# A change to a kernel

A Trainium2 kernel in Tile for eight cores. Each change is traced through the code before it is run; then its result is given, and at the end why.

## The inputs

From the reference program:

~~~python
D_MODEL = 1024
BATCH = 1
SEQ = 256
DEPTH = 1
N_META = 16
LEAD = 128
N_PAD = LEAD - N_META
M_HEADS = 4
M_HEAD_DIM = D_MODEL // M_HEADS
M_INNER = M_HEADS * M_HEAD_DIM
CONV_W = 4
CHUNK = 64
F_BIAS_LO = 3.0
F_BIAS_HI = 6.0
A_HEADS = 8
A_HEAD_DIM = D_MODEL // (2 * A_HEADS)
A_VDIM = 2 * A_HEAD_DIM
A_INNER = A_HEADS * A_VDIM
Q_BLOCK = 128
N_EXPERTS = 16
N_GROUPS = 4
EXPERTS_PER_GROUP = N_EXPERTS // N_GROUPS
TOP_K = 2
D_EXPERT = D_MODEL
DN_ALPHA = (2 * DEPTH) ** 0.25
DN_BETA = (8 * DEPTH) ** -0.25
LN_EPS = 1e-5
NEG = -1e30
SPLITS = (M_INNER, M_INNER, M_HEADS, M_HEADS, A_INNER, A_INNER, A_INNER, D_MODEL, D_MODEL)
D_IN = 7176
kernel_name = 'hybrid_mlstm_diffattn_groupmoe_block'
~~~

The reference program's inputs, by name, type and shape, before any split over the cores:

~~~text
x: bfloat16 [1, 256, 1024]
meta_tokens: bfloat16 [16, 1024]
ln_in_g: bfloat16 [1024]
ln_in_b: bfloat16 [1024]
w_in: bfloat16 [1, 1024, 7176]
conv_w: bfloat16 [1, 4, 1024]
conv_b: bfloat16 [1, 1024]
wq_m: bfloat16 [1, 4, 256, 256]
wk_m: bfloat16 [1, 4, 256, 256]
wv_m: bfloat16 [1, 4, 256, 256]
b_i: bfloat16 [1, 4]
b_f: bfloat16 [1, 4]
m_norm_g: bfloat16 [1, 1024]
lam_q1: bfloat16 [1, 64]
lam_k1: bfloat16 [1, 64]
lam_q2: bfloat16 [1, 64]
lam_k2: bfloat16 [1, 64]
a_norm_g: bfloat16 [1, 128]
w_branch_m: bfloat16 [1, 1024, 1024]
w_branch_a: bfloat16 [1, 1024, 1024]
w_out: bfloat16 [1, 1024, 1024]
ln1_g: bfloat16 [1, 1024]
ln1_b: bfloat16 [1, 1024]
ln2_g: bfloat16 [1, 1024]
ln2_b: bfloat16 [1, 1024]
w_router: bfloat16 [1024, 16]
router_bias: bfloat16 [16]
w_gate_e: bfloat16 [1, 16, 1024, 1024]
w_up_e: bfloat16 [1, 16, 1024, 1024]
w_down_e: bfloat16 [1, 16, 1024, 1024]
~~~

## The kernel

This version passes the check below. Parts that the changes do not touch are left out, as marked.

~~~python
import concourse.bass as bass
from concourse import mybir
BF, H, F = mybir.dt.bfloat16, mybir.dt.float16, mybir.dt.float32
AF = mybir.ActivationFunctionType
OP = mybir.AluOpType
AX = mybir.AxisListType
CORES = ("core_a", "core_b", "hbm")
HEADS = ("core_a", "core_b")
G8 = [list(range(8))]
ALPHA = 2.0 ** 0.25
EPS = 1e-5
CAP = 64
LAM0 = 0.8 - 0.6
NEG = -1e30
DEPTH = 4
HOLD = {18: "ya", 19: "ym", 24: "part", 29: "h1", 33: "ws"}
def input_shard_spec():
    return {
        "conv_w": (None, None, HEADS),
        "conv_b": (None, HEADS),
        "wq_m": (None, HEADS, None, None),
        "wk_m": (None, HEADS, None, None),
# ... lines 23 to 33 left out
def kernel(tc, ins, outs):
    nc = tc.nc
    pid = nc.partition_id()
    V, S, T, P, Y = nc.vector, nc.scalar, nc.tensor, nc.gpsimd, nc.sync
    TOK = ((0, 0, 16), (1, 16, 128), (2, 144, 128))
    with tc.sbuf_pool(name="sb", bufs=1) as sb, tc.psum_pool(name="ps", bufs=8) as ps, tc.manual_schedule():
        def bank(name, dt=F):
            return ps.tile([128, 512] if dt == F else [128, 1024], dt, name=name, tag="bank")
        def tl(name, shape, dt=F, tag=None):
            return sb.tile([128, *shape], dt, name=name, tag=tag or name)
        def warm(n, width=128):
            wb = bank("wb")
            for _ in range(n):
                T.matmul(wb[:, :width], lhsT=ones16[:, :128], rhs=ones16[:, :width], start=True, stop=True)
        sync = mybir.DependencyInfo(mybir.DependencyClass.Sync, mybir.DependencyReason.DATA)
        def after(inst, dep):
            tc.add_manual_dep(inst.ins, dep.ins.name, sync, reason="load order")
        win = ins["w_in"][0]
        def wload(name, n, start):
            t = tl(name, [8, n], BF, tag=name)
            Y.dma_start(out=t[:], in_=win[:, bass.ds(start, n)].rearrange("(k p) n -> p k n", p=128))
            return t
        ones16 = tl("ones16", [272], H)
        V.memset(ones16[:], 1.0)
        prow = sb.tile([16, 128], BF, name="prow")
        prow2 = sb.tile([16, 128], BF, name="prow2")
        V.memset(prow2[:], 0.0)
        xt = tl("xt", [2, 1024], BF, tag="xt")
        x3 = ins["x"][0].rearrange("(t p) d -> p t d", p=128)
        for c in range(2):
            Y.dma_start(out=xt[:, 0, c * 512 : c * 512 + 512], in_=x3[:, 0, c * 512 : c * 512 + 512])
        Y.dma_start(out=xt[:, 1], in_=x3[:, 1])
        S.preload_act_table_set("natural_log_exp_and_others")
        xme = tl("xme", [128], BF)
        S.dma_start(out=xme[:], in_=ins["meta_tokens"].rearrange("i (k d) -> (i k) d", k=8))
        S.dma_start(out=prow[0:8], in_=ins["ln_in_g"][:].rearrange("(k p) -> k p", p=128))
        S.dma_start(out=prow[8:16], in_=ins["ln_in_b"][:].rearrange("(k p) -> k p", p=128))
        I32 = mybir.dt.int32
        iof, io8, io32 = tl("iof", [128], H), tl("io8", [128], H), tl("io32", [128], H)
        pin, pii, pcl = tl("pin", [1], I32), tl("pii", [2], I32), tl("pcl", [3])
        kw = dict(allow_small_or_imprecise_dtypes=True)
        P.iota(pin[:], [[0, 1]], base=0, channel_multiplier=1)
        P.iota(iof[:], [[1, 128]], base=0, channel_multiplier=0, **kw)
        P.iota(io8[:], [[1, 16], [0, 8]], base=0, channel_multiplier=0, **kw)
        P.iota(io32[:], [[0, 4], [1, 32]], base=0, channel_multiplier=0, **kw)
        io4 = sb.tile([4, 128], H, name="io4")
        P.iota(io4[:], [[1, 4], [0, 32]], base=0, channel_multiplier=0, **kw)
        V.tensor_scalar(pii[:, 0:1], pin[:], 3, None, OP.logical_shift_right)
        V.tensor_scalar(pii[:, 1:2], pin[:], 31, None, OP.bitwise_and)
        V.tensor_copy(out=pcl[:, 0:1], in_=pin[:])
        V.tensor_copy(out=pcl[:, 1:3], in_=pii[:])
        id16t, tri = tl("id16", [128], H), tl("tri", [272], H)
        id16 = id16t[:]
        V.tensor_scalar(id16, iof[:], pcl[:, 0:1], None, OP.is_equal)
        a48s = tl("a48s", [256])
        V.tensor_scalar(a48s[:, 128:256], io8[:], pcl[:, 1:2], 0.125, OP.is_equal, OP.mult)
        idb = tl("idb", [128], BF)
        V.tensor_copy(out=idb[:], in_=id16)
        m3 = tl("m3", [384], BF)
        maskt = tl("maskt", [128], BF)
        maskd = maskt[:]
        iota1 = tl("iota1", [CAP], H)
        sel4 = sb.tile([4, 128], BF, name="sel4")
        P.dma_start(out=prow2[0:8], in_=ins["conv_w"][0].rearrange("t (j p) -> (t j) p", p=128))
# ... lines 98 to 109 left out
        def hload(name):
            t = tl(name, [2, 256], BF)
            Y.dma_start(out=t[:], in_=ins[name][0, 0].rearrange("(i p) e -> p i e", p=128))
            return t
# ... lines 114 to 125 left out
        def chunk(out, in_):
            d = Y.dma_start(out=out, in_=in_)
            n = len(chunks)
            if n in HOLD:
                held[HOLD[n]] = d
            if len(chunks) >= DEPTH:
                after(d, chunks[-DEPTH])
            chunks.append(d)
# ... lines 134 to 137 left out
        for c0, n in ((0, 512), (512, 256), (768, 256)):
            ks = 1024 // n
            for k in range(0, 8, ks):
                for e in range(2):
                    chunk(
                        we["w_down_e"][e][:, k : k + ks, c0 : c0 + n],
                        ins["w_down_e"][0, e, k * 128 : (k + ks) * 128, c0 : c0 + n].rearrange(
                            "(k p) n -> p k n", p=128
                        ),
                    )
        epst = tl("epst", [1])
        V.memset(epst[:], EPS)
        epsr = sb.tile([1, 131], F, name="epsr")
        V.memset(epsr[:, 0:128], 1.0)
        V.memset(epsr[:, 128:129], 0.0)
        V.memset(epsr[:, 129:130], EPS)
        V.memset(epsr[:, 130:131], 0.0)
        mh = tl("mh", [4])
        V.memset(mh[:], -0.5)
        zer = tl("zer", [272])
        zt = tl("zt", [3, 2])
        V.memset(zt[:], 0.0)
        nb2 = tl("nb2", [3, 2])
        V.memset(nb2[:], 0.0)
        xm = tl("xm", [2, 275], H)
        V.memset(xm[:, :, 0:3], 0.0)
        vm = tl("vm", [3, 257], H)
        V.memset(vm[:, :, 256:257], 1.0)
        sel = tl("sel", [1024], BF)
        def prsqrt(out, var, n, scale=1.0):
            ve = tl(out.tensor.name + "_ve", [4])
            V.tensor_scalar(ve[:, :n], var, scale, EPS, OP.mult, OP.add)
            P.tensor_tensor(out, ve[:, :n], mh[:, :n], OP.pow)
        def arsqrt(out, var):
            S.activation(out, var, AF.Ln, bias=epst[:])
            S.activation(out, out, AF.Exp, scale=-0.5)
        bif = sb.tile([1, 2], BF, name="bif")
        cbrow = sb.tile([1, 256], BF, name="cbrow")
        ea = tl("ea", [8, 256], H, tag="ea")
        em = tl("em", [8, 256], H, tag="em")
        comb = tl("comb", [2, 16])
        xn = tl("xn", [2, 1024], H, tag="xn")
        xnm = tl("xnm", [128], H)
        st = tl("st", [2, 6])
        mv = tl("mv", [2])
        rs0 = tl("rs0", [1])
        warm(44)
        for c in range(2):
            V.bn_stats(st[:, c], xt[:, 0, c * 512 : c * 512 + 512])
        V.bn_aggr(mv[:], st[:].rearrange("p c s -> p (c s)"))
        prsqrt(rs0[:], mv[:, 1:2], 1)
        P.dma_start(out=bif[:, 0:1], in_=ins["b_i"][:, :])
        P.dma_start(out=bif[:, 1:2], in_=ins["b_f"][:, :])
        P.dma_start(out=cbrow[:], in_=ins["conv_b"][:, :])
        mgb, mgc = tl("mgb", [2], BF), tl("mgc", [2])
        P.dma_start(out=mgb[:], in_=ins["m_norm_g"][0].rearrange("(p j) -> p j", j=2))
        lamt = sb.tile([1, 4, 64], BF, name="lamt")
        for n, nm in enumerate(["lam_q1", "lam_k1", "lam_q2", "lam_k2"]):
            P.dma_start(out=lamt[:, n], in_=ins[nm][:, :])
        sx = tl("sx", [2])
        S.activation(xn[:, 1], xt[:, 1], AF.Identity, accum_out=sx[:, 0:1])
        S.activation(xn[:, 1], xt[:, 1], AF.Square, accum_out=sx[:, 1:2])
        ms6, ms2 = tl("ms6", [6]), tl("ms2", [2])
        V.bn_stats(ms6[:], xme[:])
        V.bn_aggr(ms2[:], ms6[:])
        V.scalar_tensor_tensor(ms2[:, 1:2], ms2[:, 0:1], ms2[:, 0:1], ms2[:, 1:2], OP.mult, OP.add)
        pps = bank("pps", H)
        ppsb = pps[:].bitcast(BF)
        T.transpose(ppsb[:, :16], prow[:], idb[:16, :16])
        mp = bank("mp")
        T.matmul(mp[:, :2], lhsT=a48s[:, 128:256], rhs=ms2[:], start=True, stop=True)
        pcol = tl("pcol", [32])
        V.tensor_scalar(xn[:, 0], xt[:, 0], mv[:, 0:1], rs0[:], OP.subtract, OP.mult)
        m1x, nv1, rs1, mrs = tl("m1x", [2]), tl("nv1", [1]), tl("rs1", [1]), tl("mrs", [1])
        V.tensor_scalar(m1x[:], sx[:], 1.0 / 1024, None, OP.mult)
        V.scalar_tensor_tensor(nv1[:], m1x[:, 0:1], m1x[:, 0:1], m1x[:, 1:2], OP.mult, OP.subtract)
        V.tensor_copy(out=pcol[:, 0:16], in_=ppsb[:, :16])
        mm2, mvv = tl("mm2", [2]), tl("mvv", [1])
        V.tensor_copy(out=mm2[:], in_=mp[:, :2])
        V.scalar_tensor_tensor(mvv[:], mm2[:, 0:1], mm2[:, 0:1], mm2[:, 1:2], OP.mult, OP.subtract)
        tps = [[bank(f"tp{k}", H) for k in range(4)], [bank(f"tq{k}", H) for k in range(2)]]
        hT = tl("hT", [8, 272], H)
        def hslot(k, t):
            n = 4 if t else 2
            return tps[t][k // n][:, (k % n) * 128 : (k % n) * 128 + 128]
        def evac(eng, k, t):
            dst = hT[:, k, 16 + t * 128 : 144 + t * 128]
            if eng is S:
                S.activation(dst, hslot(k, t), AF.Identity, bias=pcol[:, 8 + k : 9 + k], scale=pcol[:, k : k + 1])
            else:
                V.tensor_scalar(dst, hslot(k, t), pcol[:, k : k + 1], pcol[:, 8 + k : 9 + k], OP.mult, OP.add)
        for k in (0, 4, 1, 5, 2, 6, 3, 7):
            T.transpose(hslot(k, 0), xn[:, 0, k * 128 : k * 128 + 128], id16)
        warm(20)
        T.transpose(ppsb[:, 16:32], prow2[:], idb[:16, :16])
        S.activation(rs1[:], nv1[:], AF.Ln, bias=epst[:], scale=-1.0)
        S.activation(rs1[:], rs1[:], AF.Exp, scale=-0.5)
        S.activation(mrs[:], mvv[:], AF.Ln, bias=epst[:], scale=-1.0)
        S.activation(mrs[:], mrs[:], AF.Exp, scale=-0.5)
        evac(V, 0, 0)
        V.tensor_scalar(xn[:, 1], xt[:, 1], m1x[:, 0:1], rs1[:], OP.subtract, OP.mult)
        for k in (1, 2, 3):
            evac(V, k, 0)
        V.tensor_scalar(xnm[:], xme[:], mm2[:, 0:1], mrs[:], OP.subtract, OP.mult)
        for k in (4, 5, 6, 7):
            evac(S, k, 0)
        for k in (4, 5, 6, 7, 0, 1, 2, 3):
            T.transpose(hslot(k, 1), xn[:, 1, k * 128 : k * 128 + 128], id16)
        warm(6)
        mt = bank("mt", H)
        T.transpose(mt[:, :128], xnm[:], id16)
        warm(18)
        V.tensor_copy(out=pcol[:, 16:32], in_=ppsb[:, 16:32])
        for k in (0, 1, 2, 3):
            evac(V, k, 1)
        for k in (4, 5, 6, 7):
            evac(S, k, 1)
        mtv = mt[:, :128].rearrange("p (i k) -> p k i", k=8)
        hm = tl("hm", [8, 16])
        V.tensor_tensor(hm[:], mtv, pcol[:, 0:8].unsqueeze(2).to_broadcast([128, 8, 16]), OP.mult)
        V.tensor_tensor(hT[:, :, 0:16], hm[:], pcol[:, 8:16].unsqueeze(2).to_broadcast([128, 8, 16]), OP.add)
        V.memset(zer[:], 0.0)
        V.memset(sel[:], 0.0)
        V.tensor_scalar(tri[:, 0:128], iof[:], pcl[:, 0:1], None, OP.is_ge)
        V.memset(tri[:, 128:272], 1.0)
        V.tensor_scalar(maskd, iof[:], pcl[:, 0:1], NEG, OP.is_gt, OP.mult)
        V.memset(m3[:, 0:128], NEG)
        V.tensor_scalar(m3[:, 128:256], iof[:], pcl[:, 0:1], NEG, OP.is_lt, OP.mult)
        V.memset(m3[:, 256:384], 0.0)
        V.tensor_scalar(a48s[:, 0:128], io32[:], pcl[:, 2:3], 0.25, OP.is_equal, OP.mult)
        V.tensor_scalar(sel4[:], io4[:], pcl[:4, 0:1], None, OP.is_equal)
        V.tensor_scalar(iota1[:], iof[:, :CAP], 1.0, None, OP.add)
        cc1 = tc.collective(replica_groups=G8, shared_outs=[ea[:].rearrange("p k f -> p (k f)"), em[:]], sems=2)
        cc = cc1.__enter__()
        V.tensor_copy(
            out=wva[:, :, 128:130],
            in_=w8[:].rearrange("p k (g h) -> p k g h", g=2)[:, :, :, bass.ds(head, 1)].rearrange("p k g h -> p k (g h)"),
        )
        P.tensor_copy(out=mgc[:], in_=mgb[:])
        hTo = tl("hTo", [8, 128], H)
        P.tensor_copy(out=hTo[:], in_=hT[:, :, bass.ds(half * 128 + 16, 128)])
        wr = tl("wr", [8, 16], BF)
        P.dma_start(out=wr[:].rearrange("p (k j) n -> p k (j n)", j=2), in_=ins["w_router"][:, :].rearrange("(k p j) n -> p k (j n)", p=128, j=2))
        rb = sb.tile([32, 16], BF, name="rb")
        P.dma_start(out=rb[:], in_=ins["router_bias"][:].unsqueeze(0).to_broadcast([32, 16]))
        lnrow = sb.tile([4, 4, 256], BF, name="lnrow")
        for n, nm in enumerate(["ln1_g", "ln1_b", "ln2_g", "ln2_b"]):
            src = ins[nm]
            src = src[:] if len(src.shape) == 1 else src[0]
            P.dma_start(out=lnrow[:, n], in_=src.rearrange("(q f) -> q f", q=4))
        lnp = tl("lnp", [4, 256], BF, tag="wo")
        s4a = tl("s4a", [8, 256], H, tag="xt")
        tok = tl("tok", [2, 1024], H, tag="xn")
        xps = []
        for j in range(2):
            xp = bank("xp")
            for k in range(8):
                T.matmul(xp[:, :272], lhsT=wxm[:, k, j * 128 : j * 128 + 128], rhs=hT[:, k], start=k == 0, stop=k == 7)
            (V.tensor_copy if j else S.copy)(out=xm[:, j, 3:275], in_=xp[:, :272])
        va = tl("va", [3, 128], H)
        for t, o, n in TOK:
            vp = bank("vp")
            for k in range(8):
                T.matmul(vp[:n, :130], lhsT=hT[:, k, o : o + n], rhs=wva[:, k], start=k == 0, stop=k == 7, skip_group_check=True)
                if k == 0:
                    T.matmul(
                        vp[:n, 128:130], lhsT=ones16[0:1, :n], rhs=bif[:], start=False, stop=False, skip_group_check=True
                    )
            V.tensor_copy(out=zt[:n, t], in_=vp[:n, 128:130])
            if t == 2:
                zabs, zmin = tl("zabs", [3]), tl("zmin", [3])
                V.scalar_tensor_tensor(zabs[:], zt[:, :, 1], -1.0, zt[:, :, 1], OP.mult, OP.min)
                V.tensor_scalar(zmin[:], zt[:, :, 1], 0.0, None, OP.min)
                ez, lz = tl("ez", [3]), tl("lz", [3])
                S.activation(ez[:], zabs[:], AF.Exp)
                S.activation(lz[:], ez[:], AF.Ln, bias=1.0)
            S.copy(out=va[:n, t], in_=vp[:n, :128])
        gates = tl("gates", [2, 3])
        V.tensor_copy(out=gates[:, 0], in_=zt[:, :, 0])
        V.tensor_tensor(gates[:, 1], lz[:], zmin[:], OP.subtract)
        ghl = tl("ghl", [2, 2, 3], H)
        V.tensor_copy(out=ghl[:, 0], in_=gates[:])
        V.tensor_tensor(ghl[:, 1], gates[:], ghl[:, 0], OP.subtract)
        dw = tl("dw", [8, 128], BF)
        for n in range(8):
            V.tensor_scalar(dw[:, n], idb[:], pcol[:, 16 + n : 17 + n], None, OP.mult)
        S.preload_act_table_set("exp_and_others")
        kap = bank("kap")
        for k in range(8):
            T.matmul(kap[:, :272], lhsT=wka[:, k], rhs=hT[:, k], start=k == 0, stop=k == 7)
        qaT = tl("qaT", [256], H)
        kaT = tl("kaT", [272], H)
        V.tensor_copy(out=kaT[:], in_=kap[:, :272])
        gbc = bank("gbc")
        gcol = bank("gcol")
        first = True
        for t, o, n in TOK:
            for z in range(2):
                T.matmul(
                    gbc[:, o:272], lhsT=ghl[:n, z, 1, t : t + 1].to_broadcast([n, 128]), rhs=tri[:n, 0 : 272 - o],
                    start=first, stop=False, skip_group_check=True,
                )
                first = False
                T.matmul(
                    gbc[:, o : o + n], lhsT=ghl[:n, z, 0, t : t + 1].to_broadcast([n, 128]), rhs=id16[:n, :n],
                    start=False, stop=t == 2 and z == 1, skip_group_check=True,
                )
        for t, o, n in TOK:
            for t2, o2, n2 in TOK[: t + 1]:
                lt = tri[:n2, 0:n] if t2 == t else tri[:n2, 128 : 128 + n]
                T.matmul(gcol[:n, 2 * t : 2 * t + 2], lhsT=lt, rhs=ghl[:n2, :, 1, t2], start=t2 == 0, stop=t2 == t)
        nbc = tl("nbc", [272])
        V.tensor_tensor_scan(nbc[:], gbc[:, :272], zer[:], 0.0, OP.max, OP.add)
        V.tensor_copy(out=nb2[:16, 0], in_=gcol[:16, 0:2])
        V.tensor_copy(out=nb2[:, 1:3].rearrange("p a b -> p (a b)"), in_=gcol[:, 2:6])
        nB = tl("nB", [3])
        V.tensor_tensor(nB[:], nb2[:, :, 0], nb2[:, :, 1], OP.add)
        Gc = tl("Gc", [3])
        V.tensor_tensor(Gc[:], nB[:], gates[:, 0], OP.add)
        nown = tl("nown", [128])
        V.tensor_copy(out=nown[:], in_=nbc[:, bass.ds(half * 128 + 16, 128)])
        earg = tl("earg", [2, 128])
        V.tensor_tensor(
            earg[:],
            m3[:, bass.ds(half * 128, 256)].rearrange("p (a b) -> p a b", a=2),
            nown[:].unsqueeze(1).to_broadcast([128, 2, 128]),
            OP.subtract,
        )
        lp, lsum = sb.tile([1, 2, 64], F, name="lp"), sb.tile([1, 2], F, name="lsum")
        lex, nl1, nlam = sb.tile([1, 2], F, name="lex"), sb.tile([1, 1], F, name="nl1"), tl("nlam", [1])
        for z in range(2):
            V.tensor_tensor_reduce(lp[:, z], lamt[:, 2 * z], lamt[:, 2 * z + 1], 1.0, 0.0, OP.mult, OP.add, lsum[:, z : z + 1])
        ET = tl("ET", [3, 128])
        qap = bank("qap")
        for k in range(8):
            T.matmul(qap[:, :256], lhsT=wqa[:, k], rhs=hT[:, k, 16:272], start=k == 0, stop=k == 7)
        S.mul(qaT[:], qap[:, :256], 0.125)
        S.activation(ET[:16, 0], nown[:16], AF.Exp, bias=Gc[:16, 0:1], scale=-1.0)
        S.activation(ET[:, 1], earg[:, 1], AF.Exp, bias=Gc[:, 1:2])
        S.activation(ET[:, 2], earg[:, 0], AF.Exp, bias=Gc[:, 2:3])
        S.activation(lex[:], lsum[:], AF.Exp)
        V.scalar_tensor_tensor(nl1[:], lex[:, 1:2], -LAM0, lex[:, 0:1], OP.add, OP.subtract)
        xc = tl("xc", [2, 272], H)
        cps = []
        def conv(j):
            cp = bank("cp")
            for tap in range(4):
                T.matmul(cp[:, :272], lhsT=dw[:, tap * 2 + j], rhs=xm[:, j, tap : tap + 272], start=tap == 0, stop=False)
            T.matmul(cp[:, :272], lhsT=cbrow[:, j * 128 : j * 128 + 128], rhs=ones16[0:1, :], start=False, stop=True)
            th = tl(f"th{j}", [272])
            S.activation(th[:], cp[:, :272], AF.Tanh, scale=0.5)
            cps.append((cp, th))
        def silu(j):
            cp, th = cps[j]
            V.scalar_tensor_tensor(xc[:, j], th[:], 1.0, cp[:, :272], OP.add, OP.mult)
        att, sss = [], []
        def scores(t):
            L = 144 + 128 * t
            nm, ax, sm = tl(f"nm{t}", [2]), tl(f"ax{t}", [2, 272], H), tl(f"sm{t}", [2])
            for z in range(2):
                s_ = bank("s_")
                T.matmul(
                    s_[:, :L], lhsT=qaT[z * 64 : z * 64 + 64, t * 128 : t * 128 + 128], rhs=kaT[z * 64 : z * 64 + 64, :L],
                    start=True, stop=False, skip_group_check=True,
                )
                T.matmul(s_[:, L - 128 : L], lhsT=idb[:], rhs=maskd, start=False, stop=True, skip_group_check=True)
                V.tensor_reduce(nm[:, z : z + 1], s_[:, :L], AX.X, OP.max, negate=True)
                sss.append(s_)
            att.append((ax, sm, nm))
        def exps(t):
            L = 144 + 128 * t
            ax, sm, nm = att[t]
            for z in range(2):
                S.activation(ax[:, z, :L], sss[2 * t + z][:, :L], AF.Exp, bias=nm[:, z : z + 1], accum_out=sm[:, z : z + 1])
        conv(0)
        scores(0)
# ... lines 414 to 420 left out
        V.tensor_copy(out=xco[:], in_=xc[:, :, bass.ds(half * 128 + 16, 128)])
        scores(1)
        V.tensor_copy(out=nlam[:], in_=nlp[:, 0:1])
# ... lines 424 to 444 left out
        def diag(t):
            rc = tl(f"rc{t}", [2])
            V.reciprocal(rc[:], att[t][1][:])
            dg = tl(f"dg{t}", [2, 128], H)
            V.tensor_scalar(dg[:, 0], id16, rc[:, 0:1], None, OP.mult)
            V.tensor_scalar(dg[:, 1], id16, rc[:, 1:2], nlam[:], OP.mult, OP.mult)
            dgs.append(dg)
# ... lines 452 to 467 left out
        def attend(t):
            o_ = bank("o_")
            for kt, o, n in TOK[: t + 2]:
                T.matmul(o_[:, :128], lhsT=ats[t][:n, kt], rhs=va[:n, kt], start=kt == 0, stop=kt == t + 1)
            S.activation(oa[:], o_[:, :128], AF.Square, accum_out=osq[:, t : t + 1])
            V.tensor_copy(out=orow[:, t], in_=o_[:, :128])
            ors = tl(f"ors{t}", [1])
            prsqrt(ors[:], osq[:, t : t + 1], 1, scale=1.0 / 128)
            ops.append(ors)
        sp = bank("sp")
# ... lines 478 to 481 left out
        WT = tl("WT", [3, 128], H)
# ... lines 483 to 491 left out
        weights_t(1)
        V.tensor_tensor_reduce(junk[:], nown[:], id16, 1.0, 0.0, OP.mult, OP.add, ncol[:])
        V.tensor_copy(out=nBo[:], in_=nB[:, bass.ds(half + 1, 1)])
        np_ = bank("num")
        for t, o, n in TOK:
            T.matmul(np_[:, :257], lhsT=WT[:n, t], rhs=vm[:n, t], start=t == 0, stop=t == 2)
        attend(0)
        S.activation(emn[:], ncol[:], AF.Exp, bias=nBo[:], scale=-1.0)
        attend(1)
        op_ = bank("op")
        for k in range(8):
            T.matmul(op_[:, :256], lhsT=hTo[:, k], rhs=wo[:, k], start=k == 0, stop=k == 7)
        to = tl("to", [256])
        S.activation(to[:], op_[:, :256], AF.Tanh, scale=0.5)
        tg = tl("tg", [2, 256])
        gps = []
        def gate(w):
            gp = bank("gp")
            for k in range(8):
                T.matmul(gp[:, :256], lhsT=w[:, k], rhs=hT[:, k, 16:272], start=k == 0, stop=k == 7)
            S.activation(tg[:, 1 - len(gps)], gp[:, :256], AF.Tanh, scale=0.5)
            gps.append(gp)
        gate(wgb)
        u, ust, umv, dn, urs = tl("u", [256]), tl("ust", [6]), tl("umv", [2]), tl("dn", [1]), tl("urs", [1])
        yaT = tl("yaT", [256], H)
        ytp = bank("yap")
        dgo = tl("dgo", [2, 128], H)
        for t in range(2):
            V.tensor_scalar(dgo[:, t], id16, ops[t][:], 1.0 - LAM0, OP.mult, OP.mult)
            T.matmul(ytp[:, t * 128 : t * 128 + 128], lhsT=orow[:, t], rhs=dgo[:, t], start=True, stop=True)
        V.scalar_tensor_tensor(u[:], to[:], 1.0, np_[:, :256], OP.add, OP.mult)
        V.tensor_copy(out=dn[:], in_=np_[:, 256:257])
        V.scalar_tensor_tensor(dn[:], dn[:], -1.0, dn[:], OP.mult, OP.max)
        V.bn_stats(ust[:], u[:])
        V.tensor_scalar(dn[:], dn[:], emn[:], 2.0 * EPS**0.5, OP.max, OP.mult)
        after(held["ya"], V.tensor_scalar(yaT[:], ytp[:, :256], pcol[:, 26:27], None, OP.mult))
        V.bn_aggr(umv[:], ust[:])
        V.scalar_tensor_tensor(dn[:], dn[:], dn[:], umv[:, 1:2], OP.mult, OP.add)
        gate(wga)
        eaf = ea[:].rearrange("p k f -> p (k f)")
        inc = cc.remote_dma_broadcast_einops(
            eaf, yaT[:], remote_sem=cc.sems[0], repeat="R (i u) f -> S (R i) (u f)", sizes=dict(i=16, u=8)
        )
        cc.wait_inc(cc.sems[0], inc, acquire=[eaf])
        P.tensor_tensor(urs[:], dn[:], mh[:, 0:1], OP.pow)
        warm(2, 256)
        for n in range(2):
            lnb = bank("lnb")
            T.matmul(
                lnb[:], lhsT=sel4[:], rhs=lnrow[:, 2 * n : 2 * n + 2].rearrange("p a b -> p (a b)"), start=True, stop=True
            )
            S.copy(out=lnp[:, 2 * n : 2 * n + 2].rearrange("p a b -> p (a b)"), in_=lnb[:])
        ym = tl("ym", [256], H)
        V.tensor_scalar(ym[:], u[:], umv[:, 0:1], urs[:], OP.subtract, OP.mult)
        ymT = tl("ymT", [256], H)
        tp = bank("ymp", H)
        for j in range(2):
            T.transpose(tp[:, j * 128 : j * 128 + 128], ym[:, j::2], id16)
        for j in range(2):
            ymt_op = V.tensor_scalar(
                ymT[:, j * 128 : j * 128 + 128], tp[:, j * 128 : j * 128 + 128], mgc[:, j : j + 1], None, OP.mult
            )
        after(held["ym"], ymt_op)
        inc = cc.remote_dma_broadcast_einops(em[:], ymT[:], remote_sem=cc.sems[1], repeat="R p f -> S p R f")
        cc.wait_inc(cc.sems[1], inc, acquire=[em[:]])
        cc1.__exit__(None, None, None)
        V.tensor_copy(out=sel[:, bass.ds(pid * 128, 128)], in_=idb[:])
        hc = tl("hc", [256], H)
        V.tensor_scalar(hc[:], hT[:, bass.ds(pid, 1), 16:272].rearrange("p a b -> p (a b)"), 2.0 * ALPHA, None, OP.mult)
        wps = []
        for t in range(2):
            for c in range(2):
                wp = bank("wp")
                T.matmul(wp[:], lhsT=hc[:, t * 128 : t * 128 + 128], rhs=sel[:, c * 512 : c * 512 + 512], start=True, stop=False)
                wps.append(wp)
        pa = bank("pa")
        for k in range(8):
            T.matmul(pa[:, :256], lhsT=wba[:, k], rhs=ea[:, k], start=k == 0, stop=k == 7)
        m2 = tl("m2", [256])
        V.scalar_tensor_tensor(m2[:], tg[:, 1], 1.0, pa[:, :256], OP.add, OP.mult)
        pms = [bank("pm"), bank("pm")]
        for t in range(2):
            for k in range(8):
                m, j = k // 2, k % 2
                T.matmul(
                    pms[t][:, :128], lhsT=wbm[:, k], rhs=em[:, 2 * m + t, j * 128 : j * 128 + 128], start=k == 0, stop=k == 7
                )
        m1 = tl("m1", [256])
        mg = tl("mg", [256], H)
        part = tl("part", [2, 1024], H, tag="part")
        cc2 = tc.collective(replica_groups=G8, shared_outs=[s4a[:]], sems=1)
        cc = cc2.__enter__()
        tss = [slice(0, 128), slice(128, 256)]
        for t, ts in enumerate(tss):
            V.scalar_tensor_tensor(m1[:, ts], tg[:, 0, ts], 1.0, pms[t][:, :128], OP.add, OP.mult)
            V.tensor_tensor(mg[:, ts], m1[:, ts], m2[:, ts], OP.add)
        for c in range(2):
            cs = slice(c * 512, c * 512 + 512)
            for t, ts in enumerate(tss):
                wp = wps[t * 2 + c]
                T.matmul(wp[:], lhsT=mg[:, ts], rhs=wout[:, cs], start=False, stop=True)
                if t:
                    part_op = S.mul(part[:, t, cs], wp[:], 0.5)
                else:
                    V.tensor_scalar(part[:, t, cs], wp[:], 0.5, None, OP.mult)
        after(held["part"], part_op)
        def a2a(dst, src, q, sem):
            return cc.remote_dma_broadcast_einops(
                dst[q * 32 : q * 32 + 32], src[:, :, q * 256 : q * 256 + 256], remote_sem=sem,
                rearrange="R (S i) t f -> S (t i) R f", sizes=dict(S=8, i=16),
            )
        def agt(dst, src, q, sem):
            return cc.remote_dma_broadcast_einops(
                dst[:, :, q * 256 : q * 256 + 256], src[q * 32 : q * 32 + 32], remote_sem=sem,
                repeat="R (t i) f -> S (R i) t f", sizes=dict(i=16, t=2),
            )
        inc = sum(a2a(s4a, part, n, cc.sems[0]) for n in range(4))
        cc.wait_inc(cc.sems[0], inc, acquire=[s4a[:]])
        cc2.__exit__(None, None, None)
        warm(16, 256)
        def ln4(r, g, b, nm, outs_):
            q = bank(nm + "q")
            T.matmul(q[:, :3], lhsT=epsr[:, 0:128], rhs=epsr[:, 128:131], start=True, stop=False)
            s6, m2_ = tl(nm + "s6", [6]), tl(nm + "m2", [3])
            V.bn_stats(s6[:], r)
            V.bn_aggr(m2_[:, 0:2], s6[:])
            V.tensor_scalar(m2_[:, 2:3], m2_[:, 0:1], -1.0, None, OP.mult)
            V.scalar_tensor_tensor(m2_[:, 1:2], m2_[:, 0:1], m2_[:, 0:1], m2_[:, 1:2], OP.mult, OP.add)
            warm(4, 256)
            T.matmul(q[:, :3], lhsT=a48s[:, 0:128], rhs=m2_[:], start=False, stop=True)
            ve, r4 = tl(nm + "ve", [1]), tl(nm + "r4", [1])
            V.tensor_scalar(ve[:], q[:, 2:3], q[:, 0:1], q[:, 1:2], OP.mult, OP.add)
            P.tensor_tensor(r4[:], ve[:], mh[:, 0:1], OP.pow)
            y = tl(nm + "y", [256])
            V.scalar_tensor_tensor(y[:], r, q[:, 0:1], g, OP.subtract, OP.mult)
            for o in outs_:
                last = V.scalar_tensor_tensor(o, y[:], r4[:], b, OP.mult, OP.add)
            return last
        sa = bank("sa")
# ... lines 631 to 637 left out
        cc.wait_inc(cc.sems[0], inc, acquire=[tok[:].rearrange("p t d -> p (t d)")])
        warm(8, 256)
        h1T = tl("h1T", [2, 128], H)
        hp = bank("h1p", H)
        for f in range(2):
            T.transpose(hp[:, f * 128 : f * 128 + 128], h1h[:, f::2], id16)
        V.tensor_copy(out=h1T[:].rearrange("p a b -> p (a b)"), in_=hp[:, :256])
        lgb = bank("lgp")
        lgp = lgb[:32, :16]
        for k in range(8):
            T.matmul(lgp, lhsT=h1T[:, k % 2, (k // 2) * 32 : (k // 2) * 32 + 32], rhs=wr[:, k], start=k == 0, stop=k == 7)
        warm(30, 256)
        def small(nm, *shape):
            return sb.tile([32, *shape], F, name=nm)
        mx = small("mx", 1)
        V.tensor_reduce(mx[:], lgp, AX.X, OP.max, negate=True)
        ex, sme = small("ex", 16), small("sme", 1)
        S.activation(ex[:], lgp, AF.Exp, bias=mx[:], accum_out=sme[:])
        rsel = small("rsel", 16)
        V.scalar_tensor_tensor(rsel[:], rb[:], sme[:], ex[:], OP.mult, OP.add)
        top, top2, gs, ing = small("top", 8), small("top2", 8), small("gs", 4), small("ing", 4)
        V.max(top[:], rsel[:])
        V.tensor_reduce(gs[:], rsel[:].rearrange("p (g e) -> p g e", e=4), AX.X, OP.max)
        V.tensor_scalar(ing[:], gs[:], top[:, 0:1], NEG, OP.is_lt, OP.mult)
        V.tensor_tensor(
            rsel[:].rearrange("p (g e) -> p g e", e=4), rsel[:].rearrange("p (g e) -> p g e", e=4),
            ing[:].unsqueeze(2).to_broadcast([32, 4, 4]), OP.add,
        )
        V.max(top2[:], rsel[:])
        wt, ws, cm = small("wt", 16), small("ws", 1), small("cm", 16)
        V.scalar_tensor_tensor(wt[:], rsel[:], top2[:, 1:2], ex[:], OP.is_ge, OP.mult, accum_out=ws[:])
        after(held["ws"], V.reciprocal(ws[:], ws[:]))
        V.tensor_scalar(cm[:], wt[:], ws[:], None, OP.mult)
# ... lines 671 to 676 left out
        mk = tl("mk", [2, 2], H)
        V.tensor_scalar(mk[:], comb[:, :, bass.ds(pid * 2, 2)], 0.0, None, OP.is_gt)
        cown = tl("cown", [2, 2])
        V.tensor_copy(out=cown[:], in_=comb[:, :, bass.ds(pid * 2, 2)])
        pp = bank("pp")
        T.matmul(pp[:, 0:2], lhsT=tri[:, :128], rhs=mk[:, 0], start=True, stop=True)
        T.matmul(pp[:, 2:4], lhsT=ones16[:, :128], rhs=mk[:, 0], start=True, stop=False)
        T.matmul(pp[:, 2:4], lhsT=tri[:, :128], rhs=mk[:, 1], start=False, stop=True)
        T.matmul(pp[:, 4:6], lhsT=ones16[:, :128], rhs=mk[:, 0], start=True, stop=False)
        T.matmul(pp[:, 4:6], lhsT=ones16[:, :128], rhs=mk[:, 1], start=False, stop=True)
        warm(5, 256)
        mk4 = tl("mk4", [4])
        V.tensor_copy(out=mk4[:], in_=mk[:].rearrange("p t e -> p (t e)"))
        oh = tl("oh", [2, 2, CAP], H)
        pw = tl("pw", [2, 2, CAP], H)
        for t in range(2):
            for e in range(2):
                n = 2 * t + e
                V.tensor_scalar(oh[:, t, e], iota1[:], pp[:, n : n + 1], mk4[:, n : n + 1], OP.is_equal, OP.mult)
        for t in range(2):
            for e in range(2):
# ... lines 698 to 714 left out
        cnt = sb.tile([1, 1], mybir.dt.int32, name="cnt")
# ... lines 716 to 718 left out
        V.tensor_scalar(ah1[:], h1h[:], ALPHA, None, OP.mult)
        hx = tl("hx", [2, 8, CAP], H, tag="wqa")
        pwT = tl("pwT", [256], H)
        def transpose_pw(pwT, pw):
            tp = bank("pwp", H)
            for t in range(2):
                T.transpose(tp[:, t * 128 : t * 128 + 128], pw[:, t].rearrange("p a b -> p (a b)"), id16)
            V.tensor_copy(out=pwT[:], in_=tp[:, :256])
        def gate_up(hx, xg, e, mid=None):
            gp = bank("gp_")
            ups = [bank("up_"), bank("up_")]
            for k in range(8):
                for j in range(8):
                    T.matmul(
                        gp[:, j * CAP : j * CAP + CAP], lhsT=we["w_gate_e"][e][:, k, j * 128 : j * 128 + 128],
                        rhs=xg[:, k, e * CAP : e * CAP + CAP],
                        start=k == 0 and j == 0, stop=k == 7 and j == 7, skip_group_check=True,
                    )
            for z in range(2):
                for k in range(8):
                    for j in range(4):
                        T.matmul(
                            ups[z][:, j * CAP : j * CAP + CAP],
                            lhsT=we["w_up_e"][e][:, k, (z * 4 + j) * 128 : (z * 4 + j) * 128 + 128],
                            rhs=xg[:, k, e * CAP : e * CAP + CAP],
                            start=k == 0 and j == 0, stop=k == 7 and j == 3, skip_group_check=True,
                        )
# ... lines 746 to 755 left out
        P.memset(ovf[:].rearrange("p t d -> p (t d)"), 0.0)
        oh2, pw2 = tl("oh2", [2, 2, CAP], H, tag="wk_m"), tl("pw2", [2, 2, CAP], H, tag="wq_m")
        xg2, hx2, pwT2 = tl("xg2", [8, 128], H, tag="wka"), tl("hx2", [2, 8, CAP], H, tag="wva"), tl("pwT2", [256], H, tag="wv_m")
        hrow = tl("hrow", [512], H, tag="kT")
        sg2 = tl("sg2", [512], F, tag="sg")
        def more():
            with tc.If(many > CAP), tc.For_i(1, (many + CAP - 1) // CAP):
                V.tensor_scalar(pos2[:], pos2[:], float(-CAP), None, OP.add)
                for t in range(2):
                    for e in range(2):
                        V.tensor_scalar(oh2[:, t, e], iota1[:], pos2[:, 2 * t + e : 2 * t + e + 1], None, OP.is_equal)
                        V.tensor_scalar(pw2[:, t, e], oh2[:, t, e], cown[:, t, e : e + 1], None, OP.mult)
                gather(xg2, oh2)
                transpose_pw(pwT2, pw2)
                for f in range(2):
                    fs = slice(f * 512, f * 512 + 512)
                    pg, pu = bank("pg"), bank("pu")
                    for pt, nm in ((pg, "w_gate_e"), (pu, "w_up_e")):
                        for k in range(8):
                            for e in range(2):
                                T.matmul(
                                    pt[e * CAP : e * CAP + CAP, :], lhsT=xg2[:, k, e * CAP : e * CAP + CAP],
                                    rhs=we[nm][e][:, k, fs], start=k == 0, stop=k == 7,
                                )
# ... lines 780 to 788 left out
                for c in range(2):
                    yp2 = bank("yp2")
                    for j in range(8):
                        for e in range(2):
                            T.matmul(
                                yp2[e * CAP : e * CAP + CAP, :], lhsT=hx2[:, e, j],
                                rhs=we["w_down_e"][e][:, j, c * 512 : c * 512 + 512], start=j == 0, stop=j == 7,
                            )
                    S.copy(out=hrow[:], in_=yp2[:])
                    for t in range(2):
                        wp = bank("wp3")
                        T.matmul(wp[:], lhsT=pwT2[:, t * 128 : t * 128 + 128], rhs=hrow[:], start=True, stop=True)
                        V.tensor_tensor(ovf[:, t, c * 512 : c * 512 + 512], ovf[:, t, c * 512 : c * 512 + 512], wp[:], OP.add)
        ye = tl("ye", [1024], H, tag="wgb")
        part2 = tl("part2", [2, 1024], H, tag="part")
# ... lines 804 to 810 left out
        def down(c, js):
            n = pieces[c].stop - pieces[c].start
            for j, e in js:
                T.matmul(
                    yps[c][e * CAP : e * CAP + CAP, :n], lhsT=hx[:, e, j],
                    rhs=we["w_down_e"][e][:, j, pieces[c]], start=j == 0, stop=j == 7,
                )
            if (7, 1) in js:
                S.copy(out=ye[:, pieces[c]], in_=yps[c][:, :n])
        def scatter(c):
            cs, n = pieces[c], pieces[c].stop - pieces[c].start
            wp = [bank("wp2"), bank("wp2")]
            if c:
                T.matmul(wp[1][:, :n], lhsT=id16, rhs=ovf[:, 1, cs], start=True, stop=False)
            for t in range(2):
                T.matmul(wp[t][:, :n], lhsT=pwT[:, t * 128 : t * 128 + 128], rhs=ye[:, cs], start=t == 0 or c == 0, stop=True)
            V.tensor_tensor(part2[:, 0, cs], wp[0][:, :n], ovf[:, 0, cs], OP.add)
            if c:
                S.copy(out=part2[:, 1, cs], in_=wp[1][:, :n])
            else:
                V.tensor_tensor(part2[:, 1, cs], wp[1][:, :n], ovf[:, 1, cs], OP.add)
        down(0, skew[:9])
        many = nc.values_load(
# ... lines 834 to 847 left out
        cc4.__exit__(None, None, None)
        warm(14, 256)
        for r in range(8):
            T.matmul(sb2[:, :256], lhsT=id16, rhs=s4b[:, r], start=False, stop=r == 7)
        fo = tl("fo", [256], BF)
        ln4(sb2[:, :256], lnp[:, 2], lnp[:, 3], "l2", [fo[:]])
        res = tl("res", [2, 1024], BF, tag="em")
        cc5 = tc.collective(replica_groups=G8, shared_outs=[res[:].rearrange("p t d -> p (t d)")], sems=2)
        cc = cc5.__enter__()
# ... lines 857 to 864 left out
~~~

## The check

Each version is built for the chip and then run in the instruction-level simulator with its race detector on. The run must end, and the outputs must be finite and agree with the reference within bounds. A version can fail by a data race, a semaphore race, a deadlock, NaN or inf, wrong values, a read of memory that it has not written, or a refusal by the build. The simulator fills memory that was never written with NaN and refuses most reads of bytes that still belong to an earlier tile. Tile gives a tile its slot at its first write; tiles of one tag take their slots in the order in which the code first writes them, while other ready work may be reordered; a deadlock over slots is found when the kernel is built.

## Change 1, to the kernel above

~~~diff
--- before.py
+++ after.py
@@ -181,7 +181,7 @@
         st = tl("st", [2, 6])
         mv = tl("mv", [2])
         rs0 = tl("rs0", [1])
-        warm(44)
+        warm(38)
         for c in range(2):
             V.bn_stats(st[:, c], xt[:, 0, c * 512 : c * 512 + 512])
         V.bn_aggr(mv[:], st[:].rearrange("p c s -> p (c s)"))
@@ -195,26 +195,20 @@
         for n, nm in enumerate(["lam_q1", "lam_k1", "lam_q2", "lam_k2"]):
             P.dma_start(out=lamt[:, n], in_=ins[nm][:, :])
         sx = tl("sx", [2])
-        S.activation(xn[:, 1], xt[:, 1], AF.Identity, accum_out=sx[:, 0:1])
+        V.tensor_scalar(em[:, 0:4].rearrange("p a b -> p (a b)"), xt[:, 1], 1.0, 0.0, OP.mult, OP.add, accum_out=sx[:, 0:1])
         S.activation(xn[:, 1], xt[:, 1], AF.Square, accum_out=sx[:, 1:2])
         ms6, ms2 = tl("ms6", [6]), tl("ms2", [2])
         V.bn_stats(ms6[:], xme[:])
-        V.bn_aggr(ms2[:], ms6[:])
-        V.scalar_tensor_tensor(ms2[:, 1:2], ms2[:, 0:1], ms2[:, 0:1], ms2[:, 1:2], OP.mult, OP.add)
         pps = bank("pps", H)
         ppsb = pps[:].bitcast(BF)
         T.transpose(ppsb[:, :16], prow[:], idb[:16, :16])
-        mp = bank("mp")
-        T.matmul(mp[:, :2], lhsT=a48s[:, 128:256], rhs=ms2[:], start=True, stop=True)
         pcol = tl("pcol", [32])
         V.tensor_scalar(xn[:, 0], xt[:, 0], mv[:, 0:1], rs0[:], OP.subtract, OP.mult)
+        V.bn_aggr(ms2[:], ms6[:])
+        V.scalar_tensor_tensor(ms2[:, 1:2], ms2[:, 0:1], ms2[:, 0:1], ms2[:, 1:2], OP.mult, OP.add)
         m1x, nv1, rs1, mrs = tl("m1x", [2]), tl("nv1", [1]), tl("rs1", [1]), tl("mrs", [1])
         V.tensor_scalar(m1x[:], sx[:], 1.0 / 1024, None, OP.mult)
         V.scalar_tensor_tensor(nv1[:], m1x[:, 0:1], m1x[:, 0:1], m1x[:, 1:2], OP.mult, OP.subtract)
-        V.tensor_copy(out=pcol[:, 0:16], in_=ppsb[:, :16])
-        mm2, mvv = tl("mm2", [2]), tl("mvv", [1])
-        V.tensor_copy(out=mm2[:], in_=mp[:, :2])
-        V.scalar_tensor_tensor(mvv[:], mm2[:, 0:1], mm2[:, 0:1], mm2[:, 1:2], OP.mult, OP.subtract)
         tps = [[bank(f"tp{k}", H) for k in range(4)], [bank(f"tq{k}", H) for k in range(2)]]
         hT = tl("hT", [8, 272], H)
         def hslot(k, t):
@@ -226,20 +220,27 @@
                 S.activation(dst, hslot(k, t), AF.Identity, bias=pcol[:, 8 + k : 9 + k], scale=pcol[:, k : k + 1])
             else:
                 V.tensor_scalar(dst, hslot(k, t), pcol[:, k : k + 1], pcol[:, 8 + k : 9 + k], OP.mult, OP.add)
+        V.tensor_copy(out=pcol[:, 0:16], in_=ppsb[:, :16])
         for k in (0, 4, 1, 5, 2, 6, 3, 7):
             T.transpose(hslot(k, 0), xn[:, 0, k * 128 : k * 128 + 128], id16)
+        mp = bank("mp")
+        T.matmul(mp[:, :2], lhsT=a48s[:, 128:256], rhs=ms2[:], start=True, stop=True)
         warm(20)
         T.transpose(ppsb[:, 16:32], prow2[:], idb[:16, :16])
+        evac(S, 4, 0)
         S.activation(rs1[:], nv1[:], AF.Ln, bias=epst[:], scale=-1.0)
         S.activation(rs1[:], rs1[:], AF.Exp, scale=-0.5)
-        S.activation(mrs[:], mvv[:], AF.Ln, bias=epst[:], scale=-1.0)
-        S.activation(mrs[:], mrs[:], AF.Exp, scale=-0.5)
         evac(V, 0, 0)
         V.tensor_scalar(xn[:, 1], xt[:, 1], m1x[:, 0:1], rs1[:], OP.subtract, OP.mult)
+        mm2, mvv = tl("mm2", [2]), tl("mvv", [1])
+        V.tensor_copy(out=mm2[:], in_=mp[:, :2])
+        V.scalar_tensor_tensor(mvv[:], mm2[:, 0:1], mm2[:, 0:1], mm2[:, 1:2], OP.mult, OP.subtract)
         for k in (1, 2, 3):
             evac(V, k, 0)
         V.tensor_scalar(xnm[:], xme[:], mm2[:, 0:1], mrs[:], OP.subtract, OP.mult)
-        for k in (4, 5, 6, 7):
+        S.activation(mrs[:], mvv[:], AF.Ln, bias=epst[:], scale=-1.0)
+        S.activation(mrs[:], mrs[:], AF.Exp, scale=-0.5)
+        for k in (5, 6, 7):
             evac(S, k, 0)
         for k in (4, 5, 6, 7, 0, 1, 2, 3):
             T.transpose(hslot(k, 1), xn[:, 1, k * 128 : k * 128 + 128], id16)
@@ -256,17 +257,6 @@
         hm = tl("hm", [8, 16])
         V.tensor_tensor(hm[:], mtv, pcol[:, 0:8].unsqueeze(2).to_broadcast([128, 8, 16]), OP.mult)
         V.tensor_tensor(hT[:, :, 0:16], hm[:], pcol[:, 8:16].unsqueeze(2).to_broadcast([128, 8, 16]), OP.add)
-        V.memset(zer[:], 0.0)
-        V.memset(sel[:], 0.0)
-        V.tensor_scalar(tri[:, 0:128], iof[:], pcl[:, 0:1], None, OP.is_ge)
-        V.memset(tri[:, 128:272], 1.0)
-        V.tensor_scalar(maskd, iof[:], pcl[:, 0:1], NEG, OP.is_gt, OP.mult)
-        V.memset(m3[:, 0:128], NEG)
-        V.tensor_scalar(m3[:, 128:256], iof[:], pcl[:, 0:1], NEG, OP.is_lt, OP.mult)
-        V.memset(m3[:, 256:384], 0.0)
-        V.tensor_scalar(a48s[:, 0:128], io32[:], pcl[:, 2:3], 0.25, OP.is_equal, OP.mult)
-        V.tensor_scalar(sel4[:], io4[:], pcl[:4, 0:1], None, OP.is_equal)
-        V.tensor_scalar(iota1[:], iof[:, :CAP], 1.0, None, OP.add)
         cc1 = tc.collective(replica_groups=G8, shared_outs=[ea[:].rearrange("p k f -> p (k f)"), em[:]], sems=2)
         cc = cc1.__enter__()
         V.tensor_copy(
@@ -304,6 +294,15 @@
                         vp[:n, 128:130], lhsT=ones16[0:1, :n], rhs=bif[:], start=False, stop=False, skip_group_check=True
                     )
             V.tensor_copy(out=zt[:n, t], in_=vp[:n, 128:130])
+            if t == 0:
+                V.memset(zer[:], 0.0)
+                V.tensor_scalar(tri[:, 0:128], iof[:], pcl[:, 0:1], None, OP.is_ge)
+                V.memset(tri[:, 128:272], 1.0)
+            if t == 1:
+                V.tensor_scalar(maskd, iof[:], pcl[:, 0:1], NEG, OP.is_gt, OP.mult)
+                V.memset(m3[:, 0:128], NEG)
+                V.tensor_scalar(m3[:, 128:256], iof[:], pcl[:, 0:1], NEG, OP.is_lt, OP.mult)
+                V.memset(m3[:, 256:384], 0.0)
             if t == 2:
                 zabs, zmin = tl("zabs", [3]), tl("zmin", [3])
                 V.scalar_tensor_tensor(zabs[:], zt[:, :, 1], -1.0, zt[:, :, 1], OP.mult, OP.min)
@@ -363,6 +362,7 @@
             nown[:].unsqueeze(1).to_broadcast([128, 2, 128]),
             OP.subtract,
         )
+        V.tensor_scalar(sel4[:], io4[:], pcl[:4, 0:1], None, OP.is_equal)
         lp, lsum = sb.tile([1, 2, 64], F, name="lp"), sb.tile([1, 2], F, name="lsum")
         lex, nl1, nlam = sb.tile([1, 2], F, name="lex"), sb.tile([1, 1], F, name="nl1"), tl("nlam", [1])
         for z in range(2):
@@ -555,6 +555,9 @@
         inc = cc.remote_dma_broadcast_einops(em[:], ymT[:], remote_sem=cc.sems[1], repeat="R p f -> S p R f")
         cc.wait_inc(cc.sems[1], inc, acquire=[em[:]])
         cc1.__exit__(None, None, None)
+        V.memset(sel[:], 0.0)
+        V.tensor_scalar(a48s[:, 0:128], io32[:], pcl[:, 2:3], 0.25, OP.is_equal, OP.mult)
+        V.tensor_scalar(iota1[:], iof[:, :CAP], 1.0, None, OP.add)
         V.tensor_copy(out=sel[:, bass.ds(pid * 128, 128)], in_=idb[:])
         hc = tl("hc", [256], H)
         V.tensor_scalar(hc[:], hT[:, bass.ds(pid, 1), 16:272].rearrange("p a b -> p (a b)"), 2.0 * ALPHA, None, OP.mult)
~~~

### Trace

1. Hunks, in order.
 - `warm(44)` becomes `warm(38)`: the matmul count into one scratch bank.
 - The sum of `xt[:, 1]` moves from `S.activation(... AF.Identity, accum_out=sx[:, 0:1])` to a `V.tensor_scalar` that writes `em[:, 0:4]` with the same `accum_out`. Tag `em`.
 - `V.bn_aggr(ms2)` and the E[x²] line move behind `xn[:, 0]`. The `mp` bank and its matmul move behind the eight `hslot(k, 0)` transposes. The `pcol[:, 0:16]` copy moves to just ahead of those transposes.
 - `evac(S, 4, 0)` moves ahead of the `rs1` pair. `mm2` and `mvv` move behind the `xn[:, 1]` line.
 - The two `S.activation(mrs...)` lines move to after `V.tensor_scalar(xnm[:], ...)`. The last S loop shrinks to `(5, 6, 7)`.
 - The constants (`zer`, `sel`, `tri`, `maskd`, `m3`, `a48s[:, 0:128]`, `sel4`, `iota1`) move to later places.
 - No semaphore, shape or DMA is altered.

2. `warm(38)`. The calls write `wb[:, :128]` with `start=True, stop=True` and nothing reads the result. The bank is one tile whether 44 or 38 matmuls go into it, so this closes.

3. The new sum: is its scratch legal, and is `em` safe? `em` is `tl("em", [8, 256], H)`; `em[:, 0:4]` is 4 × 256 = 1024 contiguous fp16 per partition, equal to the 1024 columns of `xt[:, 1]`. Both tensors lie in SBUF. It computes x·1.0 and accumulates into the fp32 column `sx[:, 0:1]`. S still writes `sx[:, 1:2]` through `Square`, so both columns exist before `m1x`. The next users of `em` are `shared_outs` of `cc1`, entered later in the code, and then `cc.remote_dma_broadcast_einops(em[:], ymT[:], ...)` and `wait_inc(..., acquire=[em[:]])`. The scratch write is the first access to `em` in the printed lines and comes ahead of `cc1.__enter__()`, so the handover is declared.

4. Without the `Identity` pass, is `xn[:, 1]` still sound? `Square` writes it, then `V.tensor_scalar(xn[:, 1], xt[:, 1], ...)` overwrites it ahead of the `hslot(k, 1)` transposes. It is the same tile under the same name, so the write-after-write is tracked.

5. `pcol` and the first evacuations. `V.tensor_copy(out=pcol[:, 0:16], in_=ppsb[:, :16])` stands after the `prow` transpose and before `evac(S, 4, 0)`, which reads `pcol[:, 12:13]` and `pcol[:, 4:5]`. Columns 0 to 15 are written by then. `hslot(4, 0)` is `tps[0][2][:, 0:128]`, transposed second in the order `(0, 4, 1, ...)`. Sound. For k = 4, 5, 6, 7 each slot is still evacuated exactly once.

6. PSUM slots. Eight slots carry tag `bank`. First writes run `wb`, `pps`, `tp0`, `tp2`, `tp1`, `tp3` (for t = 0, k // 2), then `mp`, then `wb` from `warm(20)`: eight tiles. `tq1` and `tq0` then need two slots; the first `wb` is finished, `mp` is freed by the `mm2` copy and the second `wb` has no reader. Could PE stall in a cycle? The `mp` matmul needs `ms2`, which V computes after `xn[:, 0]` without needing anything from that matmul. The `mm2` copy stands in V after `xn[:, 1]`, which needs `rs1`, and `rs1` needs `sx` and stands in S behind `evac(S, 4, 0)`, whose transpose stands ahead of the `mp` matmul. No loop over slots appears here.

7. Statistics of the meta tokens. `ms2` is written by `bn_aggr`, updated in column 1, read by the matmul into `mp`, then copied to `mm2`; `mvv` follows from `mm2`. All in write-then-read order.

8. `mrs`. The writers are `S.activation(mrs[:], mvv[:], AF.Ln, ...)` and `S.activation(mrs[:], mrs[:], AF.Exp, scale=-0.5)`. The reader is `V.tensor_scalar(xnm[:], xme[:], mm2[:, 0:1], mrs[:], OP.subtract, OP.mult)`. Before the change both writers preceded `evac(V, 0, 0)` and therefore the reader. After it the code order is: V evacuates k = 1, 2, 3; V reads `mrs` for `xnm`; S writes `mrs` with Ln; S rewrites it with Exp.
 Does an earlier write to `mrs` exist? It is made by `tl("mrs", [1])`, whose tag is its own name, and no memset of it is printed. The block runs once, not in a loop, so no previous trip supplies a value. The omitted ranges nearest this place lie well before its `tl("mrs", [1])` call and well after the read, so they cannot fill the gap.

9. Could the scheduler place the writers ahead of the reader anyway? Dependencies are taken from the order in which accesses are written. The read comes first, so the pair with `Ln` is a write-after-read: S must wait for V, not V for S. The missing edge is exactly the read-after-write that the removed lines used to give. On every schedule V therefore reads a tile that nothing has written and that has had no first write to give it a slot. If the run carried on, the bytes would be NaN and would flow through `xnm`, the `mt` transpose and `hm` into `hT[:, :, 0:16]`.

10. Remaining constants, briefly. `zer` and `tri` are written at t == 0 of the `vp` loop, ahead of `gbc` and `nbc`. `maskd` and `m3` are written at t == 1, ahead of `scores(0)` and `earg`. `sel4` is written after `earg`, ahead of the `lnb` matmuls. `sel`'s memset directly precedes its dynamic copy; `a48s[:, 0:128]` precedes `ln4`; `iota1` precedes the `oh` loop. The half `a48s[:, 128:256]` used for `mp` keeps its early write. Each first printed read follows its write.

11. Weighing. Everything closes but step 8. The read of `mrs` ahead of its first write is certain on every schedule and stands early in the kernel. It should be reported as a read of memory never written; NaN in `hT` would be only its consequence, and a refusal at build time because the tile has no slot is the smaller alternative. The forecast is a failure of that kind.

Verdict before the run: it reads memory that it has not written, or goes out of bounds (chance of passing: 2 in 100).

### Result

The version read memory that it had not written, or went out of bounds.

~~~text
concourse.bass_interp.WorkerFailure: Worker process crashed during simulation: 1 (exit code 1), 2 (exit code 1), 3 (exit code 1), 4 (exit code 1), 5 (exit code 1), 6 (exit code 1), 7 (exit code 1), 8 (exit code 1)
Worker 1 raised RuntimeError: Attempt to read data for sbuf tensor mrs_334 (id: 76) accessed memory that's uninitialized
(The other workers' errors are in this exception's `raised`, and on stderr.)
~~~

## Trying a fix

Step 8 of the trace found this fault. The tensor `mrs_334` of the message is the tile `tl("mrs", [1])`: the `xnm` line reads `mrs[:]` while the moved `Ln` and `Exp` lines, its only writers, stand after it. The repair puts the `xnm` line behind that pair.

~~~diff
--- before.py
+++ after.py
@@ -238,7 +238,7 @@
         for k in (1, 2, 3):
             evac(V, k, 0)
-        V.tensor_scalar(xnm[:], xme[:], mm2[:, 0:1], mrs[:], OP.subtract, OP.mult)
         S.activation(mrs[:], mvv[:], AF.Ln, bias=epst[:], scale=-1.0)
         S.activation(mrs[:], mrs[:], AF.Exp, scale=-0.5)
+        V.tensor_scalar(xnm[:], xme[:], mm2[:, 0:1], mrs[:], OP.subtract, OP.mult)
         for k in (5, 6, 7):
             evac(S, k, 0)
~~~

With the `xnm` line behind both `S.activation(mrs...)` lines, its read waits for `Exp`. No cycle arises: the pair needs `mvv`, which V computes before its evacuations, and `evac(S, 4, 0)` needs only `pcol` and a finished transpose. No tile or bank is added. The remaining risk is a second fault hidden by the early crash, in the `em` scratch write or a moved constant whose reader lies in a left-out range. A pass is likely. Chance of passing: 88 in 100.

The patched version passed the check.

The pass confirms the cure: V now waits for the finished `Exp`. It does not cover a chip, where the patched version was not run. Nothing of the change is given up, and the order on each engine stays as it was. The pair could instead move up behind the `mvv` line. In the forecast, "before its evacuations" is false: `evac(V, 0, 0)` precedes the `mvv` line, which precedes k = 1, 2, 3.

## Why change 1 failed

The deciding rule comes from the code order: a read written first gets no wait on the later writes. Before change 1 both writers stood ahead of `evac(V, 0, 0)` and hence ahead of the read, so Tile tracked a read-after-write. A chip would be harmed too: whatever SBUF held would scale the meta tokens and pass through `mt` and `hm` into `hT[:, :, 0:16]` (not run).

The trace in hindsight. Step 8 decided it, and step 9 made it certain by showing that the pair had become a write-after-read. Both hold.

One word of step 10 is false: the memset of `sel` does not directly precede its dynamic copy, because the `a48s[:, 0:128]` and `iota1` lines stand between them. The memset still comes first, so the step's conclusion holds.

Recounted: the slot sequence of eight tiles in step 6, the 1024 columns of step 3 and the `pcol` columns 4 and 12 of step 5 all hold. The result settles the doubt in step 11: the build accepted the kernel, and the simulator stopped at the read, so neither a refusal over a missing slot nor a NaN in an output came first. The pass of the patched version bears out that steps 3, 6 and 10 hid no second fault that this check finds.

To carry over. When a diff moves lines that write or read a tile, list every writer and reader of that tile in the new code order and check that each reader still follows the writers whose values it needs. In straight code outside `tile_critical`, unless the kernel adds or removes a dependency by hand, Tile orders the conflicting accesses of a tile as the code order says and gives a read written first no wait on a later write.
